# A change to a kernel

A Trainium2 kernel in raw Bass. Each change is traced through the code before it is run; then its result is given, and at the end why.

## The inputs

From the reference program:

~~~python
D_MODEL = 1024
BATCH = 1
SEQ = 2048
DEPTH = 1
GRID_W = 64
CTX_LEN = 256
RET_HEAD_DIM = 128
RET_WIDTH = D_MODEL // 2
RET_HEADS = RET_WIDTH // RET_HEAD_DIM
RET_CHUNK = 128
RET_EPS = 1e-5
ROPE_BASE = 10000.0
RWKV_HEAD_DIM = 64
RWKV_WIDTH = D_MODEL // 2
RWKV_HEADS = RWKV_WIDTH // RWKV_HEAD_DIM
DECAY_LORA = 64
ICLR_LORA = 64
GATE_LORA = 128
RWKV_EPS = 64e-5
N_EXPERTS = 16
EXPERT_FF = 1024
CAPACITY_FACTOR = 2
N_MOD = 6
NORM_EPS = 1e-6
STATE_SIZES = (RET_WIDTH, RET_WIDTH, RWKV_WIDTH, RWKV_WIDTH, DECAY_LORA, ICLR_LORA)
QUERY_SIZES = (RET_WIDTH, RET_WIDTH, RWKV_WIDTH, GATE_LORA, 2 * D_MODEL)
STATE_COLS = sum(STATE_SIZES)
IN_COLS = STATE_COLS + sum(QUERY_SIZES)
SHIFT_STATE_COLS = 2 * RWKV_WIDTH + DECAY_LORA + ICLR_LORA
SHIFT_QUERY_COLS = RWKV_WIDTH + GATE_LORA
SHIFT_COLS = SHIFT_STATE_COLS + SHIFT_QUERY_COLS
kernel_name = 'hybrid_retention_rwkv7_ecmoe_dit_layer'
_drawn_inputs = setup_inputs
def setup_inputs(seed: int = 0) -> dict:
    key = jax.random.key(seed)
    ks = iter(jax.random.split(key, 32))
    f32 = jnp.float32
    def nrm(shape, scale):
        return scale * jax.random.normal(next(ks), shape, f32)
    L, D = DEPTH, D_MODEL
    ret_init = jnp.log(-jnp.log1p(-(2.0 ** (-5.0 - jnp.arange(RET_HEADS, dtype=f32)))))
    return {
        'x': nrm((BATCH, SEQ, D), 1.0),
        'c': nrm((BATCH, D), 1.0),
        'ctx': nrm((BATCH, CTX_LEN, D), 1.0),
        'c_ctx': nrm((D,), 1.0),
        'w_mod': nrm((L, D, N_MOD * D), 0.5 * D ** -0.5),
        'b_mod': nrm((L, N_MOD * D), 0.02),
        'norm_g': 1.0 + nrm((L, 4, D), 0.05),
        'w_in': nrm((L, D, IN_COLS), D ** -0.5),
        'ret_log_decay': ret_init[None, None, :] + nrm((L, 2, RET_HEADS), 0.1),
        'ret_gn_g': 1.0 + nrm((L, RET_WIDTH), 0.05),
        'rwkv_mu': jax.random.uniform(next(ks), (L, 2, SHIFT_COLS), f32, 0.0, 0.5),
        'rwkv_k_k': 0.85 + nrm((L, RWKV_WIDTH), 0.05),
        'rwkv_k_a': 1.0 + nrm((L, RWKV_WIDTH), 0.05),
        'rwkv_r_k': nrm((L, RWKV_WIDTH), 0.1),
        'rwkv_w0': jax.random.uniform(next(ks), (L, 2, RWKV_WIDTH), f32, -6.0, 0.0),
        'rwkv_w2': nrm((L, 2, DECAY_LORA, RWKV_WIDTH), 0.5 * DECAY_LORA ** -0.5),
        'rwkv_a0': nrm((L, 2, RWKV_WIDTH), 0.1),
        'rwkv_a2': nrm((L, 2, ICLR_LORA, RWKV_WIDTH), ICLR_LORA ** -0.5),
        'rwkv_g2': nrm((L, GATE_LORA, RWKV_WIDTH), GATE_LORA ** -0.5),
        'rwkv_ln_g': 1.0 + nrm((L, RWKV_WIDTH), 0.05),
        'rwkv_ln_b': nrm((L, RWKV_WIDTH), 0.02),
        'w_br_ret': nrm((L, RET_WIDTH, D), RET_WIDTH ** -0.5),
        'w_br_rwkv': nrm((L, RWKV_WIDTH, D), RWKV_WIDTH ** -0.5),
        'w_out': nrm((L, D, D), D ** -0.5),
        'w_router': nrm((L, D, N_EXPERTS), D ** -0.5),
        'w_gate': nrm((L, N_EXPERTS, D, EXPERT_FF), D ** -0.5),
        'w_up': nrm((L, N_EXPERTS, D, EXPERT_FF), D ** -0.5),
        'w_down': nrm((L, N_EXPERTS, EXPERT_FF, D), EXPERT_FF ** -0.5),
    }
def setup_inputs(seed=0):
    import zlib
    import numpy as np
    out = dict(_drawn_inputs(seed))
    spreads = {}
    factors = {'rwkv_ln_b': 7.867, 'rwkv_a0': 3.592, 'rwkv_w2': 2.667}
    for name, (base, spread) in spreads.items():
        noise = np.random.default_rng([zlib.crc32(name.encode()), seed]).standard_normal(out[name].shape)
        drawn = base * np.exp(spread * noise) if base else spread * noise
        out[name] = jnp.asarray(drawn.astype(out[name].dtype))
    for name, factor in factors.items():
        out[name] = (out[name] * factor).astype(out[name].dtype)
    return out
~~~

## The kernel

This version passes the check below. Parts that the changes do not touch are left out, as marked.

~~~python
from contextlib import ExitStack
import numpy as np
import concourse.bass as bass
from concourse import mybir
F32 = mybir.dt.float32
F32R = mybir.dt.float32r
BF16 = mybir.dt.bfloat16
I32 = mybir.dt.int32
U32 = mybir.dt.uint32
ALU = mybir.AluOpType
ACT = mybir.ActivationFunctionType
AX = mybir.AxisListType
P = 128
D = 1024
# ... lines 15 to 17 left out
NT = TOK // P
# ... lines 19 to 21 left out
HALF = 512
# ... lines 23 to 29 left out
Z_RK, Z_RV, Z_K, Z_V, Z_WA, Z_GD, Z_RQ, Z_R, Z_RG, Z_MG = 0, 4, 8, 12, 16, 17, 18, 22, 26, 30
NZ = 46
START = 0
class Room:
# ... lines 34 to 51 left out
    def sem(self, name, start=None):
        self.sems.append((self.nc.alloc_semaphore(f"{self.tag}__{name}"), self.start if start is None else start))
# ... lines 54 to 97 left out
def rwkv_chunks(nc, T, hold):
    C, HC, NG, GH, LEV, B = P, 64, 2, 4, 5, 4
    SLABS = 2 * NT
    LAST = SLABS - 1
    with Room(nc, "rwc") as room:
        sb, sem = room.sb, room.sem
        ident = hold["ident"]
        ident2 = sb("ident2", [P, HC])
        ident2b = sb("ident2b", [P, HC], BF16)
        ones32 = sb("ones32", [P, 32])
        quad = sb("quad", [P, 2, 4, HC])
        level = sb("level", [P, 2, LEV, HC])
        first = sb("first", [P, 2, HC])
        firstb = sb("firstb", [P, 2, HC], BF16)
# ... lines 112 to 118 left out
        sg, L, D, D2, e_bk, e_rho, e_al, av, kd, bb, bon = [sb(n, [P, 4, C]) for n in (
            "sg", "L", "D", "D2", "e_bk", "e_rho", "e_al", "av", "kd", "bb", "bon")]
        AR = [sb(f"AR{u}", [P, 4, 2, C]) for u in range(B)]
        beta, kappa = [sb(n, [P, 4, C]) for n in ("beta", "kappa")]
        BK = [sb(f"BK{u}", [P, WH, 4, HC]) for u in range(B)]
        beta_t, kappa_t, v_t = [[sb(f"{n}{u}", [P, HALF]) for u in range(B)] for n in ("beta_t", "kappa_t", "v_t")]
        ATb, Tb, TTb, Xb, ErH, TTh = [sb(n, [P, NG, GH, HC], BF16) for n in ("ATb", "Tb", "TTb", "Xb", "ErH", "TTh")]
        T32, TT32, ImT, Er = [sb(n, [P, NG, GH, HC]) for n in ("T32", "TT32", "ImT", "Er")]
        Gr = [sb(f"Gr{u}", [P, NG, GH, HC]) for u in range(2)]
        R, U, yo = [[sb(f"{n}{t}", [P, 4 * WD]) for t in range(2)] for n in ("R", "U", "yo")]
        TTm = sb("TTm", [P, NG, GH, HC])
# ... lines 130 to 142 left out
        side = lambda s: slice(HC * s, HC * s + HC)
# ... lines 144 to 146 left out
        exists = lambda j: 0 <= j < SLABS
        const_in, scan_in, low_ok, zero_ok, copy_ok = [sem(n) for n in ("const_in", "scan_in", "low_ok", "zero_ok", "copy_ok")]
        lds, lws, low_in = [[sem(f"{n}{d}") for d in range(2)] for n in ("lds", "lws", "low_in")]
        N = dict(um=1, am=1, m1=2, trm=3, bonm=1, t0m=2, xm=2 * LEV, tm=2 * LEV, ttm=LEV, em=2, gm=6, vm0=1, vm1=1, rhm0=1, rhm1=1, uum0=1, uum1=1, ym0=1, ym1=1, sm0=1, sm1=1,
                 m1d=4, xb0=2, tt0=2, xd=2 * LEV, ed=2, erc=2, gd=6, hadd0=1, hadd1=1, hup0=1, hup1=1,
                 scan=1, kd1=1, dd=1, kd2=1, dd2=1, bd=1, fld=1, dld=1, betad=1, kappad=1,
                 atb=2, tbc=2 * LEV, ttc=LEV - 1, t32=2, tt32=1, sgu=1, asg=1, eal=1, erho=1, ebk=1, fex=1, trc=3, bonc=1,
                 rhc0=1, rhc1=1, uc0=1, uc1=1, yc0=1, yc1=1, al=1, rho=1, bonp=1, imt=2, tth=1, tti=1)
        S = {n: sem(n) for n in N}
# ... lines 156 to 159 left out
        def at(name, j, k=None):
            return N[name] * j + (N[name] if k is None else k) + START
# ... lines 162 to 165 left out
        def _(sp):
# ... lines 167 to 173 left out
            def load(j):
# ... lines 175 to 181 left out
                for n in names:
                    rows = T[n][:, ds(c, C)].rearrange("(q p) t -> p q t", p=P)
                    if n != "vS":
                        sp.dma_start(ld[d][n][:, :, :], rows).then_inc(lds[d], 16)
                        continue
                    sp.dma_start(ld[d][n][0:HC, :, :], rows[0:HC, :, :]).then_inc(lds[d], 16)
                    for s in range(2):
                        sp.dma_start(ld[d][n][HC:P, :, side(s)], rows[HC:P, :, side(1 - s)]).then_inc(lds[d], 16)
# ... lines 190 to 192 left out
            def store_rows(j, t):
                s = turn_of(j, t)
                sp.wait_ge(S[f"yc{t}"], at(f"yc{t}", j))
                heads = T["y"][j % 2, ds(slab_at(j) + HC * s, HC), :].rearrange("t (q e c) -> t e q c", q=4, e=2)
# ... lines 197 to 202 left out
            for s in range(2):
                sp.dma_start(first[side(s), :, :], T["first"][0:HC, :, 0:HC]).then_inc(const_in, 16)
                sp.dma_start(quad[side(s), :, :, :], T["quad"][0:HC, :, :, 0:HC]).then_inc(const_in, 16)
                sp.dma_start(level[side(s), :, :, :], T["level"][0:HC, :, 0:LEV, 0:HC]).then_inc(const_in, 16)
# ... lines 207 to 209 left out
            for h in range(SLABS + 3):
                if h + 2 < SLABS:
                    for n in ("am", "kd1", "kd2", "bd", "al", "rho", "bonp", "trm"):
                        sp.wait_ge(S[n], at(n, h))
                    load(h + 2)
                if h < SLABS:
# ... lines 216 to 220 left out
                if h == SLABS - 6:
# ... lines 222 to 227 left out
                    with nc.allow_non_contiguous_dma("decays of a head pair over the halves of the partitions, channel parameters over partitions"):
# ... lines 229 to 234 left out
            for t in range(2):
                sp.wait_ge(y_out[t], 32 * SLABS + START)
            sp.wait_ge(b_out, 16 * SLABS + START)
        @block.gpsimd
        def _(gp):
# ... lines 240 to 252 left out
            def bonus(j):
                gp.wait_ge(lds[j % 2], 16 * NLD * (j // 2 + 1) + START)
                gp.wait_ge(S["kd2"], at("kd2", j))
# ... lines 256 to 266 left out
            def residue(j, g):
# ... lines 268 to 270 left out
                gp.tensor_tensor(ImT[:, g, :, :], ident2[:, None, :].to_broadcast([P, GH, HC]), T32[:, g, :, :],
                                 ALU.subtract).then_inc(S["imt"], 1)
            def rounded_inverse(j):
# ... lines 274 to 277 left out
                gp.tensor_tensor(TTm[:, :, :, :].rearrange("p g h c -> p (g h) c"), TT32[:, :, :, :].rearrange("p g h c -> p (g h) c"),
                                 ident2[:, None, :].to_broadcast([P, NG * GH, HC]), ALU.subtract).then_inc(S["tti"], 1)
# ... lines 280 to 283 left out
            for h in range(SLABS):
# ... lines 285 to 292 left out
        def _(act):
            cp = lambda out, in_, n: act.activation(out, in_, ACT.Copy).then_inc(S[n], 1)
            def decays(j):
                act.wait_ge(S["um"], at("um", j))
                if j:
                    act.wait_ge(S["dd2"], at("dd2", j - 1))
                act.activation(sg[:, :, :], f4(PB[1]), ACT.Sigmoid).then_inc(S["sgu"], 1)
# ... lines 300 to 306 left out
            def scale_bk(j):
# ... lines 308 to 311 left out
                act.activation(e_bk[:, :, :], x1[:, :, :], ACT.Exp, scale=s1).then_inc(S["ebk"], 1)
# ... lines 313 to 322 left out
            def carry(j):
                act.wait_ge(S["fld"], at("fld", j))
                if j >= B:
                    act.wait_ge(S["hup0"], at("hup0", j - B))
                act.activation(F[j % B][:, :, :, :], fl[:, :, :, None].to_broadcast([P, 2, 4, WD]), ACT.Exp, scale=-DEC).then_inc(S["fex"], 1)
            def coupling(j, g):
                act.wait_ge(S["m1d"], at("m1d", j, 2 * g + 2))
                if j:
                    act.wait_ge(S["xm"], at("xm", j - 1))
                cp(ATb[:, g, :, :], BK[j % B][:, GH * g:GH * g + GH, 0, :], "atb")
            def turned(j, k):
                act.wait_ge(S["trm"], at("trm", j, k + 1))
                if j >= B:
                    act.wait_ge(S["sm1"], at("sm1", j - B))
                dst, src = ((v_t, TTP), (beta_t, XB[0]), (kappa_t, XB[1]))[k]
                cp(dst[j % B][:, :], src[:, :], "trc")
            def bonus(j):
                act.wait_ge(S["bonm"], at("bonm", j))
                if j:
                    act.wait_ge(b_out, 16 * j + START)
                cp(bo[:, :], XB[0][:, 0:C], "bonc")
            def copies(l, j):
                for g in range(NG):
                    if l:
                        act.wait_ge(S["tm"], at("tm", j, 2 * (l - 1) + g + 1))
                    else:
                        act.wait_ge(S["t0m"], at("t0m", j, g + 1))
                    cp(Tb[:, g, :, :], h4(TP[g]), "tbc")
                if l:
                    act.wait_ge(S["ttm"], at("ttm", j, l))
                    cp(TTb[:, :, :, :].rearrange("p g h c -> p (g h c)"), TTP[:, :], "ttc")
            def right_side(j, t):
                act.wait_ge(S[f"rhm{t}"], at(f"rhm{t}", j))
                cp(R[t][:, :], PB[t][:, 0:256], f"rhc{t}")
            def solved(j, t):
                act.wait_ge(S[f"uum{t}"], at(f"uum{t}", j))
                cp(U[t][:, :], PB[t][:, 0:256], f"uc{t}")
            def outputs(j, t):
                act.wait_ge(S[f"ym{t}"], at(f"ym{t}", j))
                if j:
                    act.wait_ge(y_out[t], 32 * j + START)
                cp(yo[t][:, :], PB[t][:, 256:512], f"yc{t}")
            def inverses(j):
                for g in range(NG):
                    act.wait_ge(S["tm"], at("tm", j, 2 * LEV - 1 + g))
                    if j:
                        act.wait_ge(S["em"], at("em", j - 1, g + 1))
                        act.wait_ge(S["imt"], at("imt", j - 1, g + 1))
                    cp(T32[:, g, :, :], h4(TP[g]), "t32")
                act.wait_ge(S["ttm"], at("ttm", j))
                if j:
                    act.wait_ge(S["gd"], at("gd", j - 1))
                    act.wait_ge(S["tth"], at("tth", j - 1))
                cp(TT32[:, :, :, :].rearrange("p g h c -> p (g h c)"), TTP[:, :], "tt32")
            decays(0)
            learning(0)
            scale_bk(0)
            scale_al(0)
            scale_rho(0)
            carry(0)
            act.wait_ge(const_in, 16 * NCONST + START)
            act.activation(ident2b[:, :], ident2[:, :], ACT.Copy).then_inc(copy_ok, 1)
            act.activation(firstb[:, :, :], first[:, :, :], ACT.Copy).then_inc(copy_ok, 1)
            for g in range(NG):
                coupling(0, g)
            for k in range(3):
                turned(0, k)
            decays(1)
            learning(1)
            bonus(0)
            copies(0, 0)
            for h in range(SLABS + 2):
                n, inverting, prepare = h + 1, h < SLABS, h + 1 < SLABS
                if exists(h - 2):
                    right_side(h - 2, 1)
                if inverting:
                    copies(1, h)
                if exists(h - 2):
                    solved(h - 2, 1)
                if prepare:
                    scale_bk(n)
                if inverting:
# ... lines 405 to 410 stand in the diff
                    copies(3, h)
                if prepare:
                    scale_rho(n)
                if exists(h - 2):
                    outputs(h - 2, 1)
                if exists(h - 1):
# ... lines 417 to 435 stand in the diff
                if h + 2 < SLABS:
                    learning(h + 2)
                if prepare:
                    bonus(n)
        @block.vector
        def _(ve):
            tt = ve.tensor_tensor
            def running(j):
                ve.wait_ge(S["sgu"], at("sgu", j))
                if j:
                    ve.wait_ge(S["dld"], at("dld", j - 1))
                ve.tensor_tensor_scan(L[:, :, :].rearrange("p q t -> p (q t)"), scanm[:, :, :].rearrange("p q t -> p (q t)"),
                                      sg[:, :, :].rearrange("p q t -> p (q t)"), 0.0, ALU.mult, ALU.add).then_inc(S["scan"], 1)
            def key1(j):
                ve.wait_ge(lds[j % 2], 16 * NLD * (j // 2 + 1) + START)
                ve.wait_ge(S["asg"], at("asg", j))
                if j:
                    ve.wait_ge(S["bonp"], at("bonp", j - 1))
                ve.scalar_tensor_tensor(kd[:, :, :], av[:, :, :], -1.0, ld[j % 2]["kka"][:, :, :], ALU.add, ALU.mult).then_inc(S["kd1"], 1)
            def centred(j):
                ve.wait_ge(S["scan"], at("scan", j))
                if j:
                    for n in ("ebk", "eal", "erho"):
                        ve.wait_ge(S[n], at(n, j - 1))
                tt(halves(D), halves(L), halves(L)[:, :, :, 31:32].to_broadcast([P, 4, 2, HC]), ALU.subtract).then_inc(S["dd"], 1)
            def key2(j):
                ve.wait_ge(S["kd1"], at("kd1", j))
                tt(kd[:, :, :], kd[:, :, :], ld[j % 2]["kS"][:, :, :], ALU.add).then_inc(S["kd2"], 1)
            def exclusive(j):
                ve.wait_ge(S["dd"], at("dd", j))
                tt(D2[:, :, :], D[:, :, :], sg[:, :, :], ALU.subtract).then_inc(S["dd2"], 1)
            def removal(j):
                ve.scalar_tensor_tensor(bb[:, :, :], av[:, :, :], -1.0, ld[j % 2]["kkn"][:, :, :], ALU.mult, ALU.mult).then_inc(S["bd"], 1)
            def carried(j):
                d = j % 2
                upto, after = halves(L)[:, :, :, 31], halves(D)[:, :, :, HC - 1]
                enter, leave = (upto, after) if d == 0 else (after, upto)
                s, o = turn_of(j, 0), turn_of(j, 1)
                if j:
                    ve.wait_ge(S["fex"], at("fex", j - 1))
                if j >= 2:
                    ve.wait_ge(S["dld"], at("dld", j - 2))
                tt(fl[:, 0, :], enter[:, :, s], dl[d][:, :], ALU.add)
# ... lines 479 to 491 stand in the diff
            def masked(j, z):
                ve.wait_ge(S["m1"], at("m1", j, z + 1))
                if j >= B:
                    ve.wait_ge(S["ym1"], at("ym1", j - B))
                for o in range(2):
                    tt(BK[j % B][:, GH * z + o:GH * z + o + 3:2, :, :].rearrange("p q k c -> p q (k c)"),
                       MB[z][o][:, :].rearrange("p (q m) -> p q m", q=2),
                       quad[:, j % 2, :, :].rearrange("p k c -> p (k c)")[:, None, :].to_broadcast([P, 2, 4 * HC]), ALU.mult).then_inc(S["m1d"], 1)
            def seeds(j, g):
                ve.wait_ge(S["atb"], at("atb", j, g + 1))
                if j:
                    ve.wait_ge(S["ttm"], at("ttm", j - 1))
                tt(Xb[:, g, :, :], ATb[:, g, :, :], firstb[:, j % 2, None, :].to_broadcast([P, GH, HC]), ALU.mult).then_inc(S["xb0"], 1)
                ve.wait_ge(S["xb0"], at("xb0", j, g + 1))
                tt(TTb[:, g, :, :], Xb[:, g, :, :], ident2b[:, None, :].to_broadcast([P, GH, HC]), ALU.add).then_inc(S["tt0"], 1)
            def levels(l, j):
                for g in range(NG):
                    ve.wait_ge(S["xm"], at("xm", j, 2 * l + g + 1))
                    tt(Xb[:, g, :, :], h4(XB[g]), level[:, j % 2, l, None, :].to_broadcast([P, GH, HC]), ALU.mult).then_inc(S["xd"], 1)
            def errors(j, g):
                ve.wait_ge(S["em"], at("em", j, g + 1))
                ve.wait_ge(S["imt"], at("imt", j, g + 1))
                tt(Er[:, g, :, :], h4(RB[g]), ImT[:, g, :, :], ALU.add).then_inc(S["ed"], 1)
            def rounded_error(j, g):
                ve.wait_ge(S["ed"], at("ed", j, g + 1))
                ve.tensor_copy(ErH[:, g, :, :], Er[:, g, :, :]).then_inc(S["erc"], 1)
            def refine(r, j, g):
                ve.wait_ge(S["gm"], at("gm", j, 2 * r + g + 1))
                if r == 2:
                    ve.wait_ge(S["tti"], at("tti", j))
                tt(Gr[j % 2][:, g, :, :], h4(RB[g]), (TTm if r == 2 else TT32)[:, g, :, :], ALU.add).then_inc(S["gd"], 1)
            def state(j, t):
                d = j % 2
                u, k = (j, 1) if t == 0 else (j + 2, 0)
                ve.wait_ge(S[f"sm{t}"], at(f"sm{t}", j))
                tt(H[d][:, :, :], EB[:, 0:256].rearrange("p (q c) -> p q c", q=4), Hb[d][:, :, :], ALU.add).then_inc(S[f"hadd{t}"], 1)
                ve.wait_ge(S["fex"], at("fex", u))
                ve.wait_ge(S[f"hadd{t}"], at(f"hadd{t}", j))
                tt(Hb[d][:, :, :], H[d][:, :, :], F[u % B][:, k, :, :], ALU.mult).then_inc(S[f"hup{t}"], 1)
            ve.wait_ge(scan_in, 16 + START)
            running(0)
            for part in (key1, centred, key2, exclusive, removal):
# ... lines 534 to 539 stand in the diff
            for z in range(2):
                masked(0, z)
            for g in range(NG):
                seeds(0, g)
            running(1)
            for h in range(SLABS + 2):
                n, inverting, prepare = h + 1, h < SLABS, h + 1 < SLABS
                if inverting:
                    levels(0, h)
                if exists(h - 1):
                    refine(1, h - 1, 0)
                    refine(1, h - 1, 1)
                if prepare:
                    centred(n)
                if inverting:
# ... lines 555 to 577 stand in the diff
                    masked(n, 0)
                if exists(h - 1):
                    state(h - 1, 0)
                if prepare:
                    masked(n, 1)
                    for g in range(NG):
                        seeds(n, g)
                if inverting:
                    for g in range(NG):
                        errors(h, g)
                        rounded_error(h, g)
                    refine(0, h, 0)
                    refine(0, h, 1)
                if h + 2 < SLABS:
                    running(h + 2)
        @block.tensor
        def _(pe):
            mm = pe.matmul
            def decays(j):
                d = j % 2
                pe.wait_ge(lws[d], 32 * (j // 2 + 1) + START)
                if j:
                    pe.wait_ge(S["asg"], at("asg", j - 1))
                if j >= 4:
                    pe.wait_ge(S["yc1"], at("yc1", j - 4))
                for q in range(4):
                    m = mm(f4(PB[1])[:, q, :], w2[:, d, q * P:q * P + P], wS[d][:, :], start=True, stop=True)
                m.then_inc(S["um"], 1)
            def learning(j):
                d = j % 2
                pe.wait_ge(S["sgu"], at("sgu", j))
                for q in range(4):
                    m = mm(f4(PB[1])[:, q, :], a2[:, d, q * P:q * P + P], aS[d][:, :], start=True, stop=True)
                m.then_inc(S["am"], 1)
            def pairs(j, z):
                u = j % B
                if z == 0:
                    for n in ("betad", "kappad", "al", "rho"):
                        pe.wait_ge(S[n], at(n, j))
                    if j:
                        pe.wait_ge(S["xd"], at("xd", j - 1))
                elif j:
                    pe.wait_ge(S["t32"], at("t32", j - 1))
                for q in (2 * z, 2 * z + 1):
                    for k, src in enumerate((beta, kappa)):
                        for e in range(2):
                            for s in range(2):
                                c = 256 * (q % 2) + 128 * k
                                m = mm(MB[z][s][side(e ^ s), c:c + 128].rearrange("p (a c) -> p a c", a=2), src[side(e), q, side(e ^ s)],
                                       AR[u][side(e), q, :, side(s)], start=True, stop=True)
                m.then_inc(S["m1"], 1)
            def turn(j, k):
                if k == 0:
                    pe.wait_ge(lds[j % 2], 16 * NLD * (j // 2 + 1) + START)
                    if j:
                        pe.wait_ge(S["tt32"], at("tt32", j - 1))
                else:
                    pe.wait_ge(S["m1d"], at("m1d", j, k))
                dst, src = ((TTP, ld[j % 2]["vS"]), (XB[0], beta), (XB[1], kappa))[k]
                for q in range(4):
                    m = pe.transpose(f4(dst)[:, q, :], src[:, q, :], ident[:, :])
                m.then_inc(S["trm"], 1)
            def bonus(j):
                pe.wait_ge(S["trc"], at("trc", j, 2))
                pe.wait_ge(S["bonp"], at("bonp", j))
                for q in range(4):
                    m = mm(XB[0][32 * q:32 * q + 32, 0:C], ones32[:, :], bon[:, q, :], start=True, stop=True, skip_group_check=True)
                m.then_inc(S["bonm"], 1)
            def inverse_seed(j):
                pe.wait_ge(S["m1d"], at("m1d", j))
                pe.wait_ge(S["trc"], at("trc", j, 1))
                for g in range(NG):
                    pe.wait_ge(S["tt0"], at("tt0", j, g + 1))
                    for h in range(GH):
                        for z in map(side, range(2)):
                            mm(h4(TP[g])[z, h, :], TTb[z, g, h, :], ident2b[z, :], start=(h == 0), stop=False, skip_group_check=True)
                    for z in map(side, range(2)):
                        m = mm(TTP[z, 256 * g:256 * g + 256], ident2b[z, :], TTb[z, g, :, :].rearrange("p h c -> p (h c)"),
                               start=(g == 0), stop=False, skip_group_check=True)
                    m.then_inc(S["t0m"], 1)
# ... lines 658 to 667 left out
            def double(l, j):
                for g in range(NG):
# ... lines 670 to 676 left out
                    for h in range(GH):
                        c = 256 * g + HC * h
                        for z in map(side, range(2)):
                            m = mm(TTP[z, c:c + HC], Xb[z, g, h, :], TTb[z, g, h, :], start=False, stop=l == LEV - 1, skip_group_check=True)
# ... lines 681 to 740 left out
            def state(j, t):
# ... lines 742 to 746 left out
                for key, val in ((kappa_t[u], v_t[u]), (beta_t[u], U[t])):
                    for q in range(4):
                        for e in range(2):
                            r = side(e ^ s)
                            m = mm(EB[side(e), part(0, q)], key[r, head(q, e)], val[r, part(0, q) if val is U[t] else head(q, e)],
                                   start=(val is not U[t] and q == 0), stop=val is U[t], skip_group_check=True)
# ... lines 753 to 762 left out
            decays(0)
# ... lines 764 to 773 left out
            decays(1)
# ... lines 775 to 777 left out
            for h in range(SLABS + 2):
                p, n, inverting, prepare = h - 1, h + 1, h < SLABS, h + 1 < SLABS
# ... lines 780 to 818 left out
                if h + 2 < SLABS:
                    decays(h + 2)
                if inverting:
                    double(4, h)
                if prepare:
# ... lines 824 to 826 left out
                if prepare:
# ... lines 828 to 831 left out
                if prepare:
# ... lines 833 to 836 left out
                if prepare:
# ... lines 838 to 840 left out
                if h + 2 < SLABS:
# ... lines 842 to 844 left out
                if prepare:
                    bonus(n)
def rwkv_mix(nc, T, hold, carry):
    NL, W, NB, NM, NS, NG, B = LAT // P, 512, LAT // 512, KT, 4, 4, 3
# ... lines 849 to 853 left out
    with Room(nc, "mix") as room:
        sb, sem = room.sb, room.sem
        ident, ln, eps = hold["ident"], carry["ln"], sb("eps", [P, 1])
        spread = carry["spread"]
        y = [carry["y0"]] + [sb(f"y{u}", [P, 2, HALF]) for u in range(1, B)]
# ... lines 859 to 865 left out
        raw = [carry["yr"], sb("yw", [P, 4, W])]
# ... lines 867 to 872 left out
        y_in = [carry["y_in"]] + [sem(f"y_in{u}") for u in range(1, B)]
        rows_in = [sem(f"rows_in{u}") for u in range(B)]
        w_in, gate_in, raw_in = carry["w_in"], [sem(f"gate_in{u}") for u in range(NG)], carry["raw_in"]
# ... lines 876 to 1109 left out
        def _(act):
# ... lines 1111 to 1124 left out
            def weighted(t):
                u = t % 2
                act.wait_ge(y_turned, t + 1 + START)
                if t == 0:
                    act.wait_ge(carry["const_in"], 48)
# ... lines 1130 to 1187 left out
        def _(pe):
            def spread_bonus(t):
                if t == 0:
                    pe.wait_ge(carry["const_in"], 48)
# ... lines 1192 to 1265 left out
def mixer_output(nc, T, top, hold):
    NL, NW = LAT // P, 6
    with Room(nc, "mxo") as room:
# ... lines 1269 to 1292 left out
        (turned, h_ok, parted, ev_ok, logged, mx_ok, sub_ok, ex_ok, den_ok, rden_ok, af_ok, ar_ok, a_turned, a_ok) = [sem(n) for n in (
            "turned", "h_ok", "parted", "ev_ok", "logged", "mx_ok", "sub_ok", "ex_ok", "den_ok", "rden_ok", "af_ok", "ar_ok", "a_turned", "a_ok")]
        wsrc = T["w_out"][0].rearrange("(k p) d -> k p d", p=P)
        msrc = T["mixT"].rearrange("(k p) t -> p k t", p=P)
        rows = lambda n: slice(n * P, (n + 1) * P)
        block = room.block()
        @block.sync
        def _(sp):
            def load_m(n):
                sp.dma_start(m[n % 2], msrc[:, :, rows(n)]).then_inc(m_in[n % 2], 16)
            def load_x(n):
                sp.dma_start(x[n % 2][:, :], T["tokens"][CTX + n * P:CTX + (n + 1) * P, :]).then_inc(x_in[n % 2], 16)
            def put(n):
                sp.wait_ge(x1_ok, n + 1 + START)
                sp.dma_start(T["x1"][rows(n), :], x1[n % 2][:, :]).then_inc(x1_out[n % 2], 16)
            def put_modulated(n):
                sp.wait_ge(xh_ok, n + 1 + START)
                sp.dma_start(T["xh"][rows(n), 0:D], xh[n % 2][:, :]).then_inc(xh_out[n % 2], 16)
# ... lines 1311 to 1344 left out
            with nc.allow_non_contiguous_dma("affinities behind the rows of the tokens"):
# ... lines 1346 to 1350 left out
        def _(act):
# ... lines 1352 to 1363 left out
            def moved(n):
                act.wait_ge(turned, n + 1 + START)
# ... lines 1366 to 1404 left out
        def _(ve):
# ... lines 1406 to 1418 left out
            for n in range(NL):
# ... lines 1420 to 1436 left out
                if n >= 2:
                    ve.wait_ge(xh_out[u], 16 * (n // 2) + START)
                    ve.wait_ge(turned, n - 1 + START)
# ... lines 1440 to 1455 left out
        def _(pe):
# ... lines 1457 to 1474 left out
            def turn(n):
# ... lines 1476 to 1480 left out
                t.then_inc(turned, 1)
# ... lines 1482 to 1516 left out
def choose(nc, T, top, first):
# ... lines 1518 to 1521 left out
    A, bits, ident, same, before, blocks, lanes, rep, slots = [top[n] for n in (
        "A", "bits", "ident", "same", "before", "blocks", "lanes", "rep", "slots")]
    raw, wh, wl, xg, offs, zero = [first[n] for n in ("raw", "wh", "wl", "xg", "offs", "zero")]
    with Room(nc, "cho") as room:
# ... lines 1526 to 1544 left out
        (cand_ok, cnt_ok, tot_ok, kept_ok, t_ok, step, summed, turned, hot_ok, found, placed, owned, zero_ok) = [sem(n) for n in (
            "cand_ok", "cnt_ok", "tot_ok", "kept_ok", "t_ok", "step", "summed", "turned", "hot_ok", "found", "placed", "owned", "zero_ok")]
# ... lines 1547 to 1573 left out
        def _(ve):
# ... lines 1575 to 1630 left out
            ve.wait_ge(turned, 1 + START)
# ... lines 1632 to 1661 left out
        def _(pe):
# ... lines 1663 to 1677 left out
            m.then_inc(turned, 1)
# ... lines 1679 to 1690 left out
def experts(nc, T, top, first):
# ... lines 1692 to 1695 left out
    with Room(nc, "exp", start=START) as room:
# ... lines 1697 to 1703 left out
        rows = [[first["tab"][:, 2 * u + t, :] for t in range(2)] for u in range(2)]
# ... lines 1705 to 1708 left out
        (made, made0, turned, x_hi, x_lo, silu_ok, hid_ok, h_turned, h_hi, h_lo, rows_ok, row0_ok,
         spent, spent_v) = [sem(n) for n in ("made", "made0", "turned",
# ... lines 1711 to 1748 left out
        def _(gp):
# ... lines 1750 to 1756 left out
            def body(u, i, n):
                gp.wait_ge(turned, n * 2 + 2 + START)
# ... lines 1759 to 1762 left out
                def scatter(half, t, landed):
                    gp.indirect_dma_start(moe[half], bass.IndirectOffsetOnAxis(offs[u][t][:, 0:1], 0), rows[u][t][:, half * W:(half + 1) * W], None,
# ... lines 1765 to 1786 left out
        def _(pe):
            def turn(t, n):
# ... lines 1789 to 1792 left out
                m.then_inc(turned, 1)
# ... lines 1794 to 1809 left out
            m.then_inc(turned, 1)
# ... lines 1811 to 1840 left out
        def _(act):
            def move(t, n, src=tp):
                act.wait_ge(turned, n * 2 + (t + 1) + START)
# ... lines 1844 to 2009 left out
def project(nc, T, ident, pick, rowmod, scale, biasT, cond, weights, tokens, channels, modulation):
# ... lines 2011 to 2014 left out
    S = len(ORDER)
# ... lines 2016 to 2045 left out
    with Room(nc, "fro", start=0) as room:
# ... lines 2047 to 2077 left out
        (const_ok, keep_ok, sums, root, recips, scaled, turned, hv_a, hv_v, hi_done, lo_done, mod_made, mod_moved, mod_added,
         late_ok, late_t, late_r, late_out, zeroed, zero_out) = [sem(n) for n in (
            "const_ok", "keep_ok", "sums", "root", "recips", "scaled", "turned", "hv_a", "hv_v", "hi_done", "lo_done", "mod_made", "mod_moved",
# ... lines 2081 to 2089 left out
        def _(sp):
            def rows_in(n):
                sp.wait_ge(turned, n - 2)
# ... lines 2093 to 2167 left out
                        gp.dma_start(tiled[kind + "S"][p, :, at:at + end - j0], y).then_inc(y_out[i % 4], 16)
# ... lines 2169 to 2200 left out
        def _(act):
# ... lines 2202 to 2209 left out
            def scale_rows(n):
                act.wait_ge(recips, n + 1)
                act.activation(xin[n % 3][:, :], xin[n % 3][:, :], ACT.Copy, scale=rs[n % 2][:, 0:1]).then_inc(scaled, 1)
            def apply(n):
                r = int(n < CT)
                act.wait_ge(turned, n + 1)
# ... lines 2216 to 2322 left out
        def _(pe):
            def turn(n):
                pe.wait_ge(scaled, n + 1)
# ... lines 2326 to 2330 left out
                t.then_inc(turned, 1)
# ... lines 2332 to 2402 left out
        def _(ve):
            def inverse(n):
                u = n % 2
                ve.wait_ge(root, n + 1)
                if n >= 2:
                    ve.wait_ge(scaled, n - 1)
                ve.reciprocal(rs[u][:, :], rt[u][:, :]).then_inc(recips, 1)
            def apply(n):
                r = int(n < CT)
                ve.wait_ge(turned, n + 1)
# ... lines 2413 to 2516 left out
def retention(nc, T, hold, carry):
    C, NB = P, 8
# ... lines 2519 to 2521 left out
    with Room(nc, "ret") as room:
# ... lines 2523 to 2558 left out
        rows = lambda z, n, c: T["zT"][z * P:(z + n) * P, c].rearrange("(q p) t -> p q t", p=P)
# ... lines 2560 to 2562 left out
        def _(sp):
            def load_v(i, c):
                sp.dma_start(vb[i % 2], rows(Z_RV, 4, c)).then_inc(v_in[i % 2], 16)
            def load_x(i, z, b):
                sp.dma_start(xb[i % 2][:, :, :], rows(z, 4, pair(b))).then_inc(x_in[i % 2], 16)
            sp.dma_start(kR[:, :, 0:CTX], rows(Z_RK, 4, slice(0, CTX))).then_inc(kc_in, 16)
# ... lines 2569 to 2587 left out
            def load_g(b):
# ... lines 2589 to 2593 left out
                sp.dma_start(vb[i % 2], rows(Z_RG, 4, pair(b))).then_inc(v_in[i % 2], 16)
# ... lines 2595 to 2597 left out
            for n in range(LAT // C):
# ... lines 2599 to 2604 left out
                if n == 11:
                    for u in range(2):
                        sp.wait_ge(y_out[u], 32 + START)
                    sp.dma_start(carry["yr"][:, :, :], T["yrT"].rearrange("(k p) t -> p k t", p=P)[:, :, 0:4 * C]).then_inc(carry["raw_in"], 16)
                    sp.dma_start(carry["y0"][:, :, :], T["y"][:, CTX:CTX + P, :].rearrange("d p c -> p d c")).then_inc(carry["y_in"], 16)
                    sp.dma_start(carry["spread"][:, :, :], T["spread"]).then_inc(carry["const_in"], 16)
                    with nc.allow_non_contiguous_dma("channel parameters over partitions"):
                        for j, name in enumerate(("rwkv_ln_g", "rwkv_ln_b")):
                            sp.dma_start(carry["ln"][:, j, :], T[name].rearrange("a (t p) -> p (a t)", p=P)).then_inc(carry["const_in"], 16)
                    sp.wait_ge(q_rot, NB + START)
                    for u in range(4):
                        sp.dma_start(hold["tab"][:, u, :], T["w_br_ret"][0][u * P:(u + 1) * P, :]).then_inc(carry["w_in"][u], 16)
# ... lines 2617 to 2714 left out
        def _(ve):
# ... lines 2716 to 2814 left out
            def scaled(n):
                u = n % 2
                ve.wait_ge(rooted, n - 1 + START)
                ve.reciprocal(rs[u][:, :], sd[u][:, :]).then_inc(rec, 1)
                ve.wait_ge(rec, n - 1 + START)
                if n >= 4:
                    ve.wait_ge(o_turned, n - 3 + START)
                for h in range(RH):
                    hn = 2 * (h % 2) + h // 2
                    ins = ve.tensor_scalar(heads(on[u][:, :])[:, h, :], heads(os[u][:, :])[:, hn, :], mv[u][:, hn, 0:1], rs[u][:, hn:hn + 1],
                                           ALU.subtract, ALU.mult)
                ins.then_inc(on_ok, 1)
# ... lines 2827 to 2829 left out
            for n in range(2, NT):
# ... lines 2831 to 2839 left out
                scaled(n)
            gate(LAST)
        @block.tensor
        def _(pe):
# ... lines 2844 to 2910 left out
            def outputs(n):
# ... lines 2912 to 2925 left out
                for q in range(2):
                    for a in range(2):
                        for x, st in ((qf[u], Rf[u][:, q * 256:(q + 1) * 256]), (qb[u], Rb[:, n, q, :])):
                            for j in range(2):
                                r = slice(64 * j, 64 * j + 64)
                                m = mm(out(q, j), x[r, (2 * q + a) * C:(2 * q + a + 1) * C], st[r, a * RD:(a + 1) * RD], start=False,
                                       stop=(a == 1 and x is qb[u]), skip_group_check=True)
# ... lines 2933 to 2959 left out
def tile_order():
# ... lines 2961 to 2963 left out
    turned = ctx[0:4] + [ctx[5], ctx[4], (Z_GD, "gd", 0, ACT.Copy)] + ctx[6:9] + [(Z_R + p, "r", p, ACT.Copy) for p in range(4)]
# ... lines 2965 to 2967 left out
    for i in range(46):
        if i % 3 == 1 and nt < 14:
            rest.append(turned[nt])
# ... lines 2971 to 2997 left out
    out.update(quad=quad, level=level, first=first)
# ... lines 2999 to 3046 left out
def build(nc, arrays):
# ... lines 3048 to 3053 left out
    with Room(nc, "hold", start=0) as room:
# ... lines 3055 to 3059 left out
        with Room(nc, "carry", start=0) as part:
            carry = {"yr": part.sb("yr", [P, 4, 512]), "y0": part.sb("y0", [P, 2, HALF]), "y_in": part.sem("y_in"), "raw_in": part.sem("raw_in"),
                     "w_in": [part.sem(f"w_in{u}") for u in range(4)], "spread": part.sb("spread", [2 * WH, 4, P]), "ln": part.sb("ln", [P, 2, 4]),
                     "const_in": part.sem("const_in")}
            retention(nc, T, hold, carry)
            rwkv_mix(nc, T, hold, carry)
# ... lines 3066 to 3077 left out
~~~

## The check

Each version is built for the chip and then run in the instruction-level simulator with its race detector on. The run must end, and the outputs must be finite and agree with the reference within bounds. A version can fail by a data race, a semaphore race, a deadlock, NaN or inf, wrong values, a read of memory that it has not written, or a refusal by the build. The simulator fills memory that was never written with NaN and refuses most reads of bytes that still belong to an earlier tile.

## Change 1, to the kernel above

~~~diff
--- before.py
+++ after.py
@@ -405,6 +405,7 @@
                     copies(2, h)
                 if prepare:
                     scale_al(n)
+                    carry(n)
                 if exists(h - 1):
                     right_side(h - 1, 0)
                 if inverting:
@@ -417,19 +418,18 @@
                     solved(h - 1, 0)
                 if inverting:
                     copies(4, h)
-                if prepare:
-                    carry(n)
+                if h + 2 < SLABS:
+                    decays(h + 2)
                 if inverting:
                     inverses(h)
                 if prepare:
                     coupling(n, 0)
                 if exists(h - 1):
                     outputs(h - 1, 0)
-                if h + 2 < SLABS:
-                    decays(h + 2)
                 if prepare:
+                    turned(n, 0)
                     coupling(n, 1)
-                    for k in range(3):
+                    for k in range(1, 3):
                         turned(n, k)
                 if prepare:
                     copies(0, n)
@@ -479,13 +479,17 @@
                 tt(fl[:, 1, :], enter[:, :, o], leave[:, :, s], ALU.add).then_inc(S["fld"], 1)
                 ve.wait_ge(S["fld"], at("fld", j))
                 ve.tensor_copy(dl[d][:, :], leave[:, :, o]).then_inc(S["dld"], 1)
-            def scaled(j):
+            def scaled_lower(j):
                 ve.wait_ge(S["ebk"], at("ebk", j))
                 ve.wait_ge(S["bd"], at("bd", j))
                 if j:
                     ve.wait_ge(S["trm"], at("trm", j - 1))
+                tt(beta[0:HC, :, :], bb[0:HC, :, :], e_bk[0:HC, :, :], ALU.mult)
+            def scaled(j):
+                ve.wait_ge(S["kd2"], at("kd2", j))
                 for out, rows, signal in ((beta, bb, "betad"), (kappa, kd, "kappad")):
-                    tt(out[0:HC, :, :], rows[0:HC, :, :], e_bk[0:HC, :, :], ALU.mult)
+                    if out is kappa:
+                        tt(out[0:HC, :, :], rows[0:HC, :, :], e_bk[0:HC, :, :], ALU.mult)
                     for s in range(2):
                         ins = tt(out[HC:P, :, side(s)], rows[HC:P, :, side(1 - s)], e_bk[HC:P, :, side(1 - s)], ALU.mult)
                     ins.then_inc(S[signal], 1)
@@ -534,6 +538,7 @@
                 part(0)
             ve.wait_ge(zero_ok, 1 + START)
             carried(0)
+            scaled_lower(0)
             scaled(0)
             ve.wait_ge(const_in, 16 * NCONST + START)
             ve.wait_ge(copy_ok, 2 + START)
@@ -555,23 +560,25 @@
                     levels(1, h)
                 if prepare:
                     exclusive(n)
+                    carried(n)
                 if exists(h - 1):
                     refine(2, h - 1, 0)
                     refine(2, h - 1, 1)
                 if prepare:
                     key1(n)
+                    removal(n)
                 if inverting:
                     levels(2, h)
                 if prepare:
                     key2(n)
                 if exists(h - 2) and exists(h):
                     state(h - 2, 1)
+                if prepare:
+                    scaled_lower(n)
                 if inverting:
                     levels(3, h)
                 if prepare:
-                    removal(n)
                     scaled(n)
-                    carried(n)
                 if inverting:
                     levels(4, h)
                 if prepare:
~~~

### Trace

1. Hunks, in order.
- ACT loop: `carry(n)` moves ahead of `right_side(h - 1, 0)` (`fl`, `F`, `fld`, `fex`).
- ACT loop: `decays(h + 2)` moves ahead of `inverses(h)` (`PB[1]`, `sg`, `um`, `sgu`). `turned(n, 0)` moves ahead of `coupling(n, 1)` (`TTP`, `v_t`, `trc`, `ATb`, `atb`).
- DVE definitions: `scaled` splits. `scaled_lower` takes `beta[0:HC]` and the waits on `ebk`, `bd`, `trm`; `scaled` gains a wait on `kd2`.
- DVE prologue: `scaled_lower(0)` is added before `scaled(0)`.
- DVE loop: `carried(n)` follows `exclusive(n)`, `removal(n)` follows `key1(n)`, and `scaled_lower(n)` precedes `levels(3, h)`.

2. Does early `carried(n)` read settled data? At h=0, n=1, `centred(1)` waits for scan 1 and writes `D`. `exclusive(1)` waits `S["dd"]` at 2, so both `L` and `D` are complete before `carried(1)`. Its `fl` overwrite waits fex(0), and `dl[1]` was initialised before `zero_ok`. At h=10, n=11, it waits fex(10) and dld(9). The add that reads `dl[d]` is followed by `ve.wait_ge(S["fld"], at("fld", j))` before the copy. `running(h + 2)` still waits dld(h+1) before replacing `L`. These close.

3. Can early `carry(n)` stall ACT in a cycle? It needs fld(n). Ahead of that on DVE stand `levels(0,h)`, `refine(1,h-1,*)`, `centred(n)`, `levels(1,h)` and `exclusive(n)`. ACT has just executed `copies(2,h)`, whose `tm` count comes from the doubling after `levels(1,h)`, so that chain was already needed. Up to the rise of fld(n), `exclusive` and `carried` ask only for dd(n), fex(n-1) and dld(n-2), all earlier.
The `F[j % B]` overwrite has readers `state(j-4,0)` at k=1 and `state(j-6,1)` at k=0. The hup0(j-4) wait, with DVE order putting the latter first, covers both. For n=11, slot 3 was last used by state(7,0), issued at h=8.

4. Does early `removal(n)` have its inputs? It reads `av` and `kkn`; adjacent `key1(n)` waits for lds and asg(n). The old `bb` is read only by `scaled(n-1)`, in the printed lines, and DVE's m1 wait in `masked(n-1,*)` covers that read, since PE's `pairs(n-1,0)` waited betad(n-1) and kappad(n-1). The Trainium skill warns about same-engine read-after-write: the new `bb` is read after `ve.wait_ge(S["bd"], at("bd", j))`. Closed by that line.

5. Is `beta` free when the lower half is written early? The readers are `pairs(n-1,*)` and `turn(n-1,1)`. The wait `at("trm", j - 1)` demands all three turns: at n=11 the value is 33. Matmuls complete in program order according to the skill's TensorE page. If the pairs precede the last turn, they are finished; `turn(j,1)` and `turn(j,2)` wait m1d 1 and 2, DVE results of `masked(j,0)`. For the second pair group, DVE itself also ran `masked(n-1,1)`, which waited m1(n-1,2), before this iteration. Closed.

6. Does `scaled_lower` create a wait cycle? ebk(n) comes from `scale_bk(n)`, after `copies(1,h)` and `solved(h-2,1)` on ACT. Those need DVE's `levels(0,h)` and the older slab. `levels(3,h)` is not needed there, and `state(h-2,1)` is already issued. Lines within `scale_bk` are left out; a dependency of that exponential on a later DVE result is not shown.
For `kappa`, `kd` now has its explicit kd2 wait. `betad` rises on the last upper instruction, behind the lower multiply in the same FIFO. At n=0 the order is lower, then upper; each half is written once. `e_bk` and `bb` are already waited for. All are SBUF F32 operands with partition starts 0 or 64 matching as before.

7. ACT `decays(h+2)`: PE `decays(h+2)` stands before `double(4,h)` and waits asg(h+1) and yc1(h-2). At h=2 that is asg(3), issued at the end of h=1, and yc1(0), issued by `outputs(0,1)` earlier in h=2. ACT also wants dd2(h+1), produced by `exclusive(n)` before `levels(2,h)`. None depends on `inverses(h)`. No cycle.
Is `sg` still read? `running(h+1)` and `exclusive(h+1)` are finished through dd2.

8. sgu(h+2) no longer implies yc0(h-1) or tt32(h). Does PE lean on that? `learning(h+2)` writes only `PB[1]`, whose sigmoid read is done. The closing `bonus(n)` waits trc(n,2), still behind `inverses(h)` and `outputs(h-1,0)` on ACT, so the next iteration inherits both. PE lines 823 to 844 are partly left out, so only this much is shown.

9. `turned(n,0)` before `coupling(n,1)`: can trm(n,1) need atb(n,2)? `turn(n,0)` waits lds and tt32(n-1), the latter from `inverses(h)` just before. `inverse_seed(n)`, the printed consumer of the second seed, waits trc(n,1) and hence cannot stand before `turn(n,0)`. It then waits tt0 for g=1, reached through `seeds` and atb 2, so the earlier trc does not skip `ATb`. `v_t[n%4]` waits sm1(n-4). `masked(n,1)` needs m1(n,2), fed by t32(h). Closed.

10. Last trips: with SLABS=2*NT, at h=SLABS-1 `prepare` is false, so neither `scaled_lower` nor `carried` runs. At h=SLABS-2 `decays(h+2)` is off on both engines. Each semaphore keeps its per-slab total.

11. No fault found. The riskiest new access is the early lower write of `beta`, closed by `ve.wait_ge(S["trm"], at("trm", j - 1))` together with the earlier `masked` wait on m1. The remaining risk lies in omitted PE and ACT waits. Forecast: the version passes.

Verdict before the run: it passes the check (chance of passing: 87 in 100).

### Result

The version passed the check. It also gave the right result on a Trainium2 chip.

## Why change 1 passed

A near version failed with a data race:

~~~text
RaceCondition: Single-core race (core 0)
READ(rwc__kd) without proper synchronization with prior op WRITE(rwc__kd) which is DVE instruction #688, but this READ is only synchronized with DVE instructions through #687.
Prior Instruction I-15279 : DVE TensorTensor wait:S[rwc__kd1]>=2 out=[dt.float32@rwc__kd_set:[[512, 128], [1, 512]]] in=[dt.float32@rwc__kd_set:[[512, 128], [1, 512]], dt.float32@rwc__kS1_set:[[512, 128], [1, 512]]] op=AluOpType.add  update:S[rwc__kd2]++1
Current Instruction I-15290 : DVE TensorTensor out=[dt.float32@rwc__kappa_set:[[512, 64], [1, 512]]] in=[dt.float32@rwc__kd_set:[[512, 64], [1, 512]], dt.float32@rwc__e_bk_set:[[512, 64], [1, 512]]] op=AluOpType.mult 
~~~

From that version to this one:

~~~diff
--- before.py
+++ after.py
@@ -487,4 +487,5 @@
                 tt(beta[0:HC, :, :], bb[0:HC, :, :], e_bk[0:HC, :, :], ALU.mult)
             def scaled(j):
+                ve.wait_ge(S["kd2"], at("kd2", j))
                 for out, rows, signal in ((beta, bb, "betad"), (kappa, kd, "kappad")):
                     if out is kappa:
~~~

The easiest place to break is the lower-half `kappa` multiply in `scaled(n)`, which reads `kd`. Before the change `removal(n)` ran after `key2(n)` on DVE, so `ve.wait_ge(S["bd"], at("bd", j))` in `scaled` also covered the `kd` write. Now `removal(n)` follows `key1(n)`, ahead of `key2(n)`, and the `bd` wait sits in `scaled_lower`. It no longer says anything about `kd2`. The added `ve.wait_ge(S["kd2"], at("kd2", j))` restores the order.

The near version lacked exactly that line. Its message names the pair: the DVE write of `kd` I-15279 (#688), waiting `kd1>=2`, so slab 1, with `kd2++`; and the `kappa` multiply I-15290, a 64-partition read of `kd` synchronised only through #687. In the prologue `key2` still precedes `removal`, so slab 0 was covered.

The deciding rule comes from the message: DVE queue order alone does not order a same-engine write and read. The Trainium skill's VectorE page says likewise that the DRAIN is no such guarantee, but also measures that one intervening DVE op removes the stale read. Here `scaled_lower(1)`, two ops of `levels(3, 0)` and two upper `beta` multiplies intervene, so the near version's harm on a chip is not run and doubtful.

The trace in hindsight. Step 6 decided it, with "`kappa` ... now has its explicit kd2 wait". It did not say why the wait is needed: `removal(n)` moved ahead of `key2(n)`, so `bd` stopped covering `kd`. Step 11 then named the lower `beta` write as the riskiest access, while the near version failed on `kd`.

Step 4 is false in "The old `bb` is read only by `scaled(n-1)`": `scaled_lower(n-1)` reads `bb[0:HC, :, :]` too. It is also covered: PE's `pairs(n-1,0)` waits betad(n-1) and kappad(n-1), and DVE waits its m1 in `masked(n-1,*)` before `removal(n)`, so the write-after-read conclusion stands.

Step 2 rested on left-out lines for the initialisation of `dl[1]`; steps 6 and 8 left `scale_bk` and PE lines open. The clean run settles those doubts for the simulator, and the chip gave the right result.

To carry over. When a DVE producer is moved ahead of another one, check every consumer whose wait on the moved producer's semaphore also covered the other. Here `bd` stopped covering `kd`, and a wait on `kd2` had to take its place.
